# A change to a kernel

A Trainium2 kernel in Tile. Each change is traced through the code before it is run; then its result is given, and at the end why.

## The inputs

From the reference program:

~~~python
D_MODEL = 1024
BATCH = 1
SEQ = 256
DEPTH = 2
GRID_W = 64
CTX_LEN = 256
D_FF = 2816
N_MOD = 9
LN_EPS = 1e-5
S5_WIDTH = 512
S5_GROUP = 16
S5_GROUPS = S5_WIDTH // S5_GROUP
S5_STATE = 64
S5_DT_MIN = 0.001
S5_DT_MAX = 0.1
NA_HEADS = 8
NA_HEAD_DIM = 64
NA_WIDTH = NA_HEADS * NA_HEAD_DIM
WIN_H = 8
WIN_W = 16
CONV_WIDTH = 512
CONV_K = 3
N_BRANCH = 3
BRANCH_WIDTH = 512
COL_U = 0
COL_K = COL_U + S5_WIDTH
COL_V = COL_K + NA_WIDTH
COL_Q = COL_V + NA_WIDTH
COL_Z = COL_Q + NA_WIDTH
COL_B = COL_Z + CONV_WIDTH
COL_C = COL_B + CONV_WIDTH
COL_G = COL_C + CONV_WIDTH
D_IN = COL_G + N_BRANCH * D_MODEL
kernel_name = 'hybrid_s5_natten_shortconv_macaron_trunk'
~~~

The reference program's inputs, by name, type and shape:

~~~text
x: float32 [1, 256, 1024]
c: float32 [1, 1024]
ctx: float32 [1, 256, 1024]
c_ctx: float32 [1024]
w_mod: float32 [2, 1024, 9216]
b_mod: float32 [2, 9216]
ln_g: float32 [2, 3, 1024]
ln_b: float32 [2, 3, 1024]
ffn_wg: float32 [2, 2, 1024, 2816]
ffn_wu: float32 [2, 2, 1024, 2816]
ffn_wd: float32 [2, 2, 2816, 1024]
w_in: float32 [2, 1024, 6656]
s5_lam_re: float32 [2, 2, 32, 64]
s5_lam_im: float32 [2, 2, 32, 64]
s5_log_dt: float32 [2, 2, 32]
s5_b_re: float32 [2, 2, 32, 64, 16]
s5_b_im: float32 [2, 2, 32, 64, 16]
s5_c_re: float32 [2, 2, 32, 16, 64]
s5_c_im: float32 [2, 2, 32, 16, 64]
s5_d: float32 [2, 512]
s5_w_glu: float32 [2, 512, 512]
na_rpb: float32 [2, 8, 15, 31]
conv_w: float32 [2, 3, 512]
w_branch: float32 [2, 3, 512, 1024]
w_out: float32 [2, 1024, 1024]
~~~

## The kernel

This version passes the check below. Parts that the changes do not touch are left out, as marked.

~~~python
import math
from collections import deque
from contextlib import ExitStack
import concourse.bass as bass
import concourse.tile as tile
from concourse import mybir
F32 = mybir.dt.float32
F32R = mybir.dt.float32r
I32 = mybir.dt.int32
AF = mybir.ActivationFunctionType
OP = mybir.AluOpType
PSUM = bass.MemoryType.PSUM
DEPTH = 2
D = 1024
KT = 8
FT = 22
TOK = 512
HALF = {0: slice(0, 256), 1: slice(256, 512)}
ALPHA = (2.0 * DEPTH) ** 0.25
EPS = 1e-5
NEG = -1e30
N_RAW, N_HL, N_BIG, N_SLOT, N_SMALL, N_TINY = 3, 3, 4, 69, 7, 6
class Filler:
    def __init__(self):
        self.q = deque()
        self.debt = 0.0
    def add(self, g):
        self.q.append(g)
    def step(self):
        while self.q:
            try:
                return next(self.q[0])
            except StopIteration:
                self.q.popleft()
        return None
    def fill(self, us):
        self.debt += us
        while self.debt > 0:
            c = self.step()
            if c is None:
                self.debt = 0.0
                return
            self.debt -= c
    def drain(self, upto=None):
        while self.q and (upto is None or upto in self.q):
            self.step()
        self.debt = 0.0
def block_order():
    order = []
    def ffn(l, j):
        for f in range(FT):
            order.append(("wg", l, j, f))
            order.append(("wu", l, j, f))
        for m in range(KT):
            for p in range(3):
                order.append(("wd", l, j, m, p))
# ... lines 57 to 78 left out
def build(tc, nc, A, stop=None, dump=None):
    ctx = ExitStack()
    with ctx:
        _build(ctx, tc, nc, A, stop, dump)
def _build(ctx, tc, nc, A, stop, dump):
    V, S, PE = nc.vector, nc.scalar, nc.tensor
    cst = ctx.enter_context(tc.tile_pool(name="cst", bufs=1))
    ring = ctx.enter_context(tc.tile_pool(name="ring", bufs=1))
    sb = ctx.enter_context(tc.tile_pool(name="sb", bufs=1))
    pp = ctx.enter_context(tc.tile_pool(name="pp", bufs=1, space=PSUM))
    ctx.enter_context(tc.manual_schedule())
    uid = [0]
    def nm(p):
        uid[0] += 1
        return f"{p}_{uid[0]}"
    def slot(name="s", shape=(128, 512), dt=F32):
        return sb.tile(list(shape), dt, name=nm(name), tag="slot", bufs=N_SLOT)
    def small(name="q", shape=(128, 256), dt=F32):
        return sb.tile(list(shape), dt, name=nm(name), tag="small", bufs=N_SMALL)
    def tiny(name="w", n=8):
        return sb.tile([128, n], F32, name=nm(name), tag="tiny", bufs=N_TINY)
    def big(name="b", shape=(128, 1024), dt=F32):
        return ring.tile(list(shape), dt, name=nm(name), tag="big", bufs=N_BIG)
    def bank(name="ps", shape=(128, 512)):
        return pp.tile(list(shape), F32, name=nm(name), tag="ps", bufs=8)
    def const(name, shape, dt=F32, tag=None):
        return cst.tile(list(shape), dt, name=name, tag=tag or name)
    def vtt(o, a, b, op):
        V.tensor_tensor(o, a, b, op=op)
    def stt(o, a, s, b, op0, op1):
        V.scalar_tensor_tensor(o, a, s, b, op0=op0, op1=op1)
    def ts(o, a, s1, s2, op0, op1=None):
        if op1 is None:
            V.tensor_scalar(o, a, s1, None, op0=op0)
        else:
            V.tensor_scalar(o, a, s1, s2, op0=op0, op1=op1)
    def act(o, a, f, **k):
        S.activation(o, a, f, **k)
    def mm(o, l, r, start, stop):
        PE.matmul(o, l, r, start=start, stop=stop)
    def mm3(o, whi, wlo, xhi, xlo, start, stop):
        mm(o, whi, xhi, start, False)
        mm(o, whi, xlo, False, False)
        mm(o, wlo, xhi, False, stop)
    def split(hi, lo, src, scale=None):
        if scale is None:
            act(hi, src, AF.Copy)
            vtt(lo, src, hi.bitcast(F32), OP.subtract)
        else:
            act(hi, src, AF.Copy, scale=scale)
            stt(lo, src, scale, hi.bitcast(F32), OP.mult, OP.subtract)
    F = Filler()
    order = block_order()
    state = {"load": 0, "split": 0, "use": 0}
    raw, hl = {}, {}
    def source(key):
        k = key[0]
        if k in ("wg", "wu"):
# ... lines 137 to 150 left out
    def do_load(i):
        src, n = source(order[i])
        t = ring.tile([128, 1024], F32, name=nm("raw"), tag="raw", bufs=N_RAW)
        nc.sync.dma_start(t[:, :n], src)
        raw[i] = (t, n)
    def do_split(i):
        t, n = raw.pop(i)
        hi = ring.tile([128, 1024], F32R, name=nm("whi"), tag="whi", bufs=N_HL)
        lo = ring.tile([128, 1024], F32R, name=nm("wlo"), tag="wlo", bufs=N_HL)
        split(hi[:, :n], lo[:, :n], t[:, :n])
        hl[i] = (hi.rearrange("p (k c) -> p k c", c=128), lo.rearrange("p (k c) -> p k c", c=128))
    def prefetch(i, sp):
        n = len(order)
        while state["split"] < min(sp, n):
            if state["load"] <= state["split"]:
                do_load(state["load"])
                state["load"] += 1
            do_split(state["split"])
            state["split"] += 1
        while state["load"] < min(state["split"] + N_RAW, n):
            do_load(state["load"])
            state["load"] += 1
    def get(key, held=0):
        i = state["use"]
        assert order[i] == key, (order[i], key)
        state["use"] += 1
        prefetch(i, i - held + N_HL)
        return hl.pop(i)
    cT = const("cT", [128, KT, 2])
    nc.sync.dma_start(cT, A["cT"])
    sc_t = const("sc_t", [128, KT, 2])
    act(sc_t, cT, AF.Silu)
    bmod = const("bmod", [128, DEPTH, 9, KT])
    lng = const("lng", [128, DEPTH, 3, KT])
    lnb = const("lnb", [128, DEPTH, 3, KT])
    alng = const("alng", [128, DEPTH, 3, KT])
    alnb = const("alnb", [128, DEPTH, 3, KT])
    convw = const("convw", [128, DEPTH, 3, 4])
    ident = const("ident", [128, 128])
# ... lines 190 to 196 left out
    modt = {}
    def load_consts():
        for t, n in ((bmod, "bmod"), (lng, "lng"), (lnb, "lnb"), (convw, "convw"), (ident, "ident"),
                     (gmask, "gmask")):
            nc.sync.dma_start(t, A[n])
        ts(alng, lng, ALPHA, None, OP.mult)
        ts(alnb, lnb, ALPHA, None, OP.mult)
    mraw = {}
    def mod_load(l, ch, k):
        t = big("mraw")
        nc.sync.dma_start(t, A["wmod"][l, ch, k])
        mraw[l, ch, k] = t
    def mod_chunk(l, chs):
        seq = [(ch, k) for ch in chs for k in range(KT)]
        mod_load(l, *seq[0])
        mod_load(l, *seq[1])
        for n, (ch, k) in enumerate(seq):
            if k == 0:
                acc = [big("macc") for _ in range(2)]
            t = mraw.pop((l, ch, k))
            for s in range(2):
                c = sc_t[:, k, s:s + 1]
                if k == 0:
                    ts(acc[s], t, c, None, OP.mult)
                else:
                    stt(acc[s], t, c, acc[s], OP.mult, OP.add)
                if s == 1 and n + 2 < len(seq):
                    mod_load(l, *seq[n + 2])
                yield 0.6 if k == 0 else 1.13
            if k == KT - 1:
                yield from mod_sum(l, ch, acc)
    def mod_sum(l, ch, acc):
        yield 0.0
        p = bank("modps")
        for m in range(KT):
            for s in range(2):
                mm(p[:, 2 * m + s:2 * m + s + 1], acc[s][:, m * 128:(m + 1) * 128], ones_c, True, True)
        t = const(f"mod{l}_{ch}", [128, KT, 2])
        vtt(t, p[:, :2 * KT].rearrange("p (m s) -> p m s", s=2),
            bmod[:, l, ch, :, None].to_broadcast([128, KT, 2]), OP.add)
        modt[l, ch] = t
        yield 0.1
    def mod_vectors(l, i, sh, sc, lm):
        a = const(f"hA{l}_{i}", [128, KT, 2])
        b = const(f"hB{l}_{i}", [128, KT, 2])
        g = lng[:, l, i, :, None].to_broadcast([128, KT, 2])
        bb = lnb[:, l, i, :, None].to_broadcast([128, KT, 2])
        stt(a, modt[lm, sc], 1.0, g, OP.add, OP.mult)
        stt(b, modt[lm, sc], 1.0, bb, OP.add, OP.mult)
        vtt(b, b, modt[lm, sh], OP.add)
        return a, b
    ax = [None] * KT
    H = {}
    def new_h():
        for m in range(KT):
            H[m] = (slot("hhi", dt=F32R), slot("hlo", dt=F32R))
    def put_h(m, sl, t, a, b):
        w = sl.stop - sl.start
        hf = slot("hf")
        ts(hf[:, :w], t, a, b, OP.mult, OP.add)
        split(H[m][0][:, sl], H[m][1][:, sl], hf[:, :w])
    class Norm:
        def __init__(self, streams):
            self.streams = streams
            self.lo = min(HALF[s].start for s in streams)
            self.sl = slice(self.lo, TOK)
            self.sd = slot("sd")
            self.sq = slot("sq")
        def evac(self, m, ps, gate, streams):
            for s in streams:
                stt(ax[m][:, HALF[s]], ps[:, HALF[s]], gate[:, m, s:s + 1], ax[m][:, HALF[s]], OP.mult, OP.add)
        def shift(self):
            ps = bank("shift")
            sl = self.sl
            for m in range(4):
                r = slot("rr", dt=F32R)
                act(r[:, sl], ax[m][:, sl], AF.Copy)
                mm(ps[:, sl], ones_r, r[:, sl], m == 0, m == 3)
            for m in range(KT):
                vtt(ax[m][:, sl], ax[m][:, sl], ps[:, sl], OP.subtract)
                if m < 4:
                    self.accumulate(m, sl)
        def accumulate(self, m, sl):
            q = self.sq if m == 0 else slot("sqt")
            act(q[:, sl], ax[m][:, sl], AF.Square)
            if m == 0:
                return
            if m == 1:
                vtt(self.sd[:, sl], ax[0][:, sl], ax[1][:, sl], OP.add)
            else:
                vtt(self.sd[:, sl], self.sd[:, sl], ax[m][:, sl], OP.add)
            vtt(self.sq[:, sl], self.sq[:, sl], q[:, sl], OP.add)
        def stats(self, s):
            base = HALF[s].start
            p = bank("stat")
            for g in range(2):
                c = slice(base + g * 128, base + (g + 1) * 128)
                mm(p[:, g:g + 1], self.sd[:, c], ones_d, True, True)
                mm(p[:, 2 + g:3 + g], self.sq[:, c], ones_d, True, True)
            w = tiny("st", 24)
            de, va, y, u, o = (w[:, 4 * i:4 * i + 2] for i in range(5))
            yi = w[:, 20:22].bitcast(I32)
            V.tensor_copy(de, p[:, 0:2])
            vtt(u, de, de, OP.mult)
            vtt(va, p[:, 2:4], u, OP.subtract)
            ts(va, va, 0.0, EPS, OP.max, OP.add)
            ts(yi, va.bitcast(I32), 1, None, OP.logical_shift_right)
            ts(y.bitcast(I32), yi, -1.0, float(0x5f3759df), OP.mult, OP.add)
            for _ in range(3):
                vtt(u, y, y, OP.mult)
                stt(u, u, -0.5, va, OP.mult, OP.mult)
                stt(y, u, 1.5, y, OP.add, OP.mult)
            vtt(o, de, y, OP.mult)
            b = bank("bc")
            for i, v in enumerate((y, o)):
                for g in range(2):
                    PE.transpose(b[:, i * 256 + g * 128:i * 256 + (g + 1) * 128],
                                 v[:, g:g + 1].to_broadcast([128, 128]), ident)
            return b
        def normal(self, m, s, b):
            sl = HALF[s]
            t = slot("lt")
            vtt(t[:, :256], ax[m][:, sl], b[:, 0:256], OP.mult)
            vtt(t[:, :256], t[:, :256], b[:, 256:512], OP.subtract)
            return t[:, :256]
        def apply(self, l, i, s, b, vec):
            sl = HALF[s]
            for m in range(KT):
                t = self.normal(m, s, b)
                put_h(m, sl, t, vec[0][:, m, s:s + 1], vec[1][:, m, s:s + 1])
                act(ax[m][:, sl], t, AF.Identity, scale=alng[:, l, i, m:m + 1], bias=alnb[:, l, i, m:m + 1])
        def finish(self, l, i, b, out):
            for m in range(KT):
                t = self.normal(m, 1, b)
                y = slot("y")
                ts(y[:, :256], t, lng[:, l, i, m:m + 1], lnb[:, l, i, m:m + 1], OP.mult, OP.add)
                nc.sync.dma_start(out[m * 128:(m + 1) * 128, :], y[:, :256])
    ones_d = const("ones_d", [128, 1])
    V.memset(ones_d, 1.0 / D)
    def span(streams):
        return slice(min(HALF[s].start for s in streams), TOK)
    def product(ps, blk, sl, k0=0, n=KT, total=KT, hsrc=None):
        hsrc = H if hsrc is None else hsrc
        hi, lo = blk
        for k in range(n):
            x = hsrc[k0 + k]
            mm3(ps[:, sl], hi[:, k, :], lo[:, k, :], x[0][:, sl], x[1][:, sl], k0 + k == 0, k0 + k == total - 1)
    def ffn(l, j, streams, rate, halfgate, tail):
        sl = span(streams)
        G = {}
        def gated(f, psg, psu, c):
            if f not in G:
                G[f] = (slot("ghi", dt=F32R), slot("glo", dt=F32R))
            s = slot("silu")
            act(s[:, c], psg[:, c], AF.Silu)
            vtt(s[:, c], s[:, c], psu[:, c], OP.mult)
            split(G[f][0][:, c], G[f][1][:, c], s[:, c])
        for f in range(FT):
            wg = get(("wg", l, j, f))
            psg = bank("psg")
            if f == 0 and len(streams) == 2:
                wu = get(("wu", l, j, f), 1)
                psu = bank("psu")
                for s in streams:
                    product(psg, wg, HALF[s])
                    product(psu, wu, HALF[s])
                    gated(f, psg, psu, HALF[s])
            else:
                product(psg, wg, sl)
                psu = bank("psu")
                wu = get(("wu", l, j, f))
                product(psu, wu, sl)
                gated(f, psg, psu, sl)
            F.fill(rate)
        residual(l, 0 if j == 0 else 2, streams, halfgate, rate,
                 lambda m, p: ("wd", l, j, m, p), (8, 8, 6), G, tail)
    def residual(l, i, streams, gate, rate, key, cuts, src, tail):
        sl = span(streams)
        total = sum(cuts)
        N = Norm(streams)
        for m in range(KT):
            ps = bank("psd")
            blks = []
            if m < KT - 1 or len(streams) == 1:
                k0 = 0
                for p, n in enumerate(cuts):
                    product(ps, get(key(m, p)), sl, k0, n, total, src)
                    k0 += n
                N.evac(m, ps, gate, streams)
                if m == 3:
                    N.shift()
                if m >= 4:
                    N.accumulate(m, sl)
                F.fill(rate)
            else:
                blks = [get(key(m, p), p) for p in range(len(cuts))]
                for s in streams:
                    k0 = 0
                    for p, n in enumerate(cuts):
                        product(ps, blks[p], HALF[s], k0, n, total, src)
                        k0 += n
                    N.evac(m, ps, gate, [s])
                    N.accumulate(m, HALF[s])
                    b = N.stats(s)
                    if s == streams[0]:
                        tail_begin(tail)
                    N.apply(l, i, s, b, tail[1])
        if len(streams) == 1:
            b = N.stats(1)
            if tail is None:
                N.finish(l, i, b, A["out"])
            else:
                tail_begin(tail)
                N.apply(l, i, 1, b, tail[1])
    def tail_begin(tail):
        new_h()
    SP = {}
    def s5_pre(l):
        lam = const(f"lam{l}", [128, 3, 32], tag="lam")
        nc.sync.dma_start(lam, A["slam"][l])
        lr = [const(f"lr{l}_{r}", [128, 32, 5], tag=f"lr{r}") for r in range(2)]
        lv = [const(f"lv{l}_{r}", [128, 32, 4], tag=f"lv{r}") for r in range(2)]
        dec = const(f"dec{l}", [128, 32], tag="dec")
        e4 = const(f"e4{l}", [128, 2, 32], tag="e4")
        fb = const(f"fb{l}", [128, 2, 32], tag="fb")
        SP[l] = dict(lr=lr, lv=lv, dec=dec, e4=e4, fb=fb)
        W = slot("s5w", (128, 16, 32))
        W2 = slot("s5w2", (128, 16, 32))
        w = [W[:, i, :] for i in range(16)] + [W2[:, i, :] for i in range(16)]
        MAGIC = 12582912.0
        def rnd(o, x, s):
            ts(o, x, s, MAGIC, OP.mult, OP.add)
            ts(o, o, MAGIC, None, OP.subtract)
        def expo(o, x, n, r, p):
            rnd(n, x, 1.4426950408889634)
# ... lines 432 to 471 left out
        def sq(o0, o1, x0, x1, t):
            vtt(t, x0, x0, OP.mult)
            vtt(o0, x1, x1, OP.mult)
            vtt(o0, t, o0, OP.subtract)
            stt(o1, x0, 2.0, x1, OP.mult, OP.mult)
        c2, s2, t, l1r, l1i = w[10], w[11], w[12], w[13], w[14]
        sq(c2, s2, cs, sn, t)
        sq(e4[:, 0, :], e4[:, 1, :], c2, s2, t)
        vtt(c2, e4[:, 0, :], e4[:, 0, :], OP.mult)
        vtt(s2, e4[:, 1, :], e4[:, 1, :], OP.mult)
        vtt(c2, c2, s2, OP.add)
        ts(c2, c2, -0.5, 1.5, OP.mult, OP.add)
        vtt(e4, e4, c2[:, None, :].to_broadcast([128, 2, 32]), OP.mult)
        vtt(c2, ea, ea, OP.mult)
        vtt(dec, c2, c2, OP.mult)
        yield 1.2
        vtt(l1r, ea, cs, OP.mult)
        vtt(l1i, ea, sn, OP.mult)
        P = [None, (l1r, l1i)] + [(w[16 + 2 * i], w[17 + 2 * i]) for i in range(3)]
# ... lines 491 to 499 left out
        one, zero = w[22], w[23]
# ... lines 501 to 503 left out
        def cols(x, d):
            return x.rearrange("p (b d g) -> p b d g", d=2, g=2)[:, :, d, :]
# ... lines 506 to 532 left out
    def cmul(o0, o1, a0, a1, b0, b1, t, neg=False):
        vtt(o0, a0, b0, OP.mult)
        vtt(t, a1, b1, OP.mult)
        vtt(o0, o0, t, OP.subtract)
        vtt(o1, a0, b1, OP.mult)
        vtt(t, a1, b0, OP.mult)
        if neg:
            stt(o1, o1, -1.0, t, OP.mult, OP.subtract)
        else:
            vtt(o1, o1, t, OP.add)
    def phasors(l, q, E):
        e4 = SP[l]["e4"]
# ... lines 545 to 556 left out
    def s5(l, U, YT, streams):
        sp = SP[l]
        ctx_out = len(streams) == 2
        c0 = 0 if ctx_out else 64
        E = {}
        part, tabs, work = {}, {}, {}
# ... lines 563 to 582 left out
        def tables(b):
            cols = slice(4 * b, 4 * b + 4)
            bc, bb, bd, vt, t = part.pop(b)
            VT = []
# ... lines 587 to 597 left out
            RC = []
# ... lines 599 to 617 left out
            T = slot("t7", (128, 2, 7, 32))
# ... lines 619 to 624 left out
            L = small("L", (128, 2, 4, 32))
# ... lines 626 to 629 left out
        def states(b):
            m, p0 = b // 2, 2 * (b % 2)
            VT = tabs[b][0]
# ... lines 633 to 650 left out
            M = [slot("M", (128, 4, 128)) for _ in range(2)]
# ... lines 652 to 655 left out
            def scan(s):
                for r in range(2):
                    for c in range(4):
                        if s == 0:
                            init = 0.0
                        else:
                            k = 64 if c < 2 else 127
                            init = M[r][:, c, k:k + 1]
                        V.tensor_tensor_scan(t[2 * r][:, c, 64 * s:64 * s + 64], sp["dec"][:, 4 * b + c:4 * b + c + 1].to_broadcast([128, 64]),
                                             t[2 * r][:, c, 64 * s:64 * s + 64], init, op0=OP.mult, op1=OP.add)
# ... lines 666 to 693 left out
        Y = {}
        def readout(b):
            m = b // 2
            VT, RC, L = tabs.pop(b)
            M = work.pop(b)
# ... lines 699 to 729 left out
    def attention(l, f, kq, Vt, yb, streams, bias):
# ... lines 731 to 770 left out
        def turn(hh, s):
            P = st[hh, s]
# ... lines 773 to 799 left out
        units = [(hh, s) for hh in range(2) for s in streams]
# ... lines 801 to 823 left out
    def bias_load(i=None):
        if not bias_todo:
            return
        i = bias_free[0] if i is None else i
        k = bias_todo.popleft()
        nc.sync.dma_start(bias_tiles[i][:, 256:512], A["bias"][k[0], k[1], k[2]])
        bias_q.append((k, i))
    bias_free = [0]
    def bias_next(*k):
        kk, i = bias_q.popleft()
        assert kk == k
        bias_free[0] = i
        return i
    def mixer(l, streams, gate, tail, rates):
        sl = span(streams)
        two = len(streams) == 2
        full = slice(0, TOK)
        U, YT = {}, {}
        for m in range(4):
            ps = bank("psu")
            product(ps, get(("in", l, m)), full)
            U[m] = slot("U", (128, 4, 128))
            v = ps.rearrange("p (c j) -> p c j", j=4)
            for pl in range(4):
                for j in range(4):
                    S.copy(U[m][32 * j:32 * j + 32, pl, :], v[32 * pl:32 * pl + 32, :, j])
            F.fill(rates[0])
        scan = s5(l, U, YT, streams)
        F.add(scan)
        Vt = {}
        pv = [bank("pvv") for _ in range(4)]
        for p in range(4):
            hi, lo = get(("v", l, p))
            hi, lo = (x.rearrange("p k c -> p (k c)") for x in (hi, lo))
            for k in range(2):
                c = slice(512 * k, 512 * k + 512)
                kk = 2 * p + k
                for t in range(4):
# ... lines 862 to 872 left out
        def advance(n):
            for _ in range(n):
                if not run:
                    return
                try:
                    next(run[0])
                except StopIteration:
                    run.popleft()
# ... lines 881 to 924 left out
        macc, mh = {}, {}
        for br in (2, 1, 0):
# ... lines 927 to 931 left out
            for m in range(KT):
# ... lines 933 to 944 left out
                if br == 0:
                    mh[m] = (slot("mhi", dt=F32R), slot("mlo", dt=F32R))
                    split(mh[m][0][:, sl], mh[m][1][:, sl], macc[m][:, sl])
                F.fill(rates[2])
        residual(l, 1, streams, gate, rates[3], lambda m, p: ("out", l, m), (8,), mh, tail)
    def s5_out(l, YT, sl):
        g, gh = {}, {}
        for m in range(4):
            g[m] = YT[m].rearrange("p c i -> p (c i)")
            act(g[m][:, sl], g[m][:, sl], AF.Gelu_apprx_tanh)
        for m in range(4):
            gh[m] = (slot("gghi", dt=F32R), slot("gglo", dt=F32R))
            split(gh[m][0][:, sl], gh[m][1][:, sl], g[m][:, sl])
        ya = {}
        for m in range(4):
            ps = bank("glu")
            product(ps, get(("glu", l, m)), sl, 0, 4, 4, gh)
            s = slot("gs")
            act(s[:, sl], ps[:, sl], AF.Sigmoid)
            vtt(s[:, sl], s[:, sl], g[m][:, sl], OP.mult)
            ya[m] = (slot("yahi", dt=F32R), slot("yalo", dt=F32R))
            split(ya[m][0][:, sl], ya[m][1][:, sl], s[:, sl])
        return ya
    def run_all(g):
        for _ in g:
            pass
    g0 = mod_chunk(0, (1, 0))
    next(g0)
    load_consts()
    for m in range(KT):
        ax[m] = slot("ax")
        nc.sync.dma_start(ax[m], A["xt"][:, m * TOK:(m + 1) * TOK])
    run_all(g0)
    new_h()
    mod1 = const("mod1", [128, KT, 2])
    ts(mod1, modt[0, 1], 1.0, None, OP.add)
    for s in range(2):
        for m in range(KT):
            put_h(m, HALF[s], ax[m][:, HALF[s]], mod1[:, m, s:s + 1], modt[0, 0][:, m, s:s + 1])
    for m in range(KT):
        act(ax[m], ax[m], AF.Copy, scale=ALPHA)
    for l in range(DEPTH):
        last = l == DEPTH - 1
        if l == 0:
            F.add(mod_chunk(0, (2, 3, 4, 5, 6, 7, 8)))
        F.add(s5_pre(l))
        vec = {}
        hg = {}
        class Late:
            def __init__(self, fn):
                self.fn = fn
            def __getitem__(self, i):
                if i not in (0, 1):
                    raise IndexError
                self.v = getattr(self, "v", None) or self.fn()
                return self.v[i]
        def half_gate(ch):
            t = const(f"hg{l}_{ch}", [128, KT, 2])
            ts(t, modt[l, ch], 0.5, None, OP.mult)
            return t
        class LateGate:
            def __init__(self, fn):
                self.fn = fn
                self.v = None
            def __getitem__(self, i):
                if self.v is None:
                    self.v = self.fn()
                return self.v[i]
        both, one = [0, 1], [1]
        ffn(l, 0, both, 4.0, LateGate(lambda: half_gate(2)),
            (None, Late(lambda: mod_vectors(l, 0, 3, 4, l))))
        F.drain()
        mixer(l, one if last else both, LateGate(lambda: modt[l, 5]),
              (None, Late(lambda: mod_vectors(l, 1, 6, 7, l))), (2.0, 4.0, 4.0, 0.0))
        F.drain()
        if not last:
            F.add(mod_chunk(l + 1, (0, 1, 2, 3, 4, 5, 6, 7, 8)))
            ffn(l, 1, both, 5.0, LateGate(lambda: half_gate(8)),
                (None, Late(lambda: mod_vectors(l, 2, 0, 1, l + 1))))
            F.drain()
        else:
            ffn(l, 1, one, 0.0, LateGate(lambda: half_gate(8)), None)
def arrays_of(np, i):
    f = np.ascontiguousarray
    a = {}
    L = DEPTH
# ... lines 1031 to 1054 left out
    a["wglu"] = f(i["s5_w_glu"].reshape(L, 4, 128, 4, 128).transpose(0, 3, 2, 1, 4).reshape(L, 4, 128, 512))
    a["convw"] = f(i["conv_w"].reshape(L, 3, 4, 128).transpose(3, 0, 1, 2))
    def cols_of(t):
        return t.reshape(L, 2, 8, 2, 2, 64).transpose(0, 4, 5, 2, 1, 3).reshape(L, 128, 32)
    dt = np.broadcast_to(i["s5_log_dt"][..., None], (L, 2, 32, 64))
    a["slam"] = f(np.stack([cols_of(i["s5_lam_re"]), cols_of(i["s5_lam_im"]), cols_of(dt)], axis=2))
    bc = [i["s5_b_re"], i["s5_b_im"], i["s5_c_re"].transpose(0, 1, 2, 4, 3), i["s5_c_im"].transpose(0, 1, 2, 4, 3)]
    bc = np.stack(bc, axis=1).reshape(L, 4, 2, 8, 2, 2, 64, 16)
    a["sbc"] = f(bc.transpose(0, 3, 5, 6, 1, 2, 4, 7).reshape(L, 8, 128, 4, 4, 16))
    sd = np.zeros((L, 8, 32, 2, 32), i["s5_d"].dtype)
    d = i["s5_d"].reshape(L, 8, 2, 32)
# ... lines 1066 to 1068 left out
    row, col = np.arange(4), np.arange(64)
# ... lines 1070 to 1077 left out
    bias = np.full((L, 8, 256, 256), NEG, i["na_rpb"].dtype)
# ... lines 1079 to 1087 left out
def kernel(**inputs):
# ... lines 1089 to 1093 left out
    A = {n: nc.dram_tensor(n, a.shape, mybir.dt.from_np(a.dtype), kind="ExternalInput").ap()
         for n, a in arrays.items()}
    A["out"] = nc.dram_tensor("out", (D, 256), F32, kind="ExternalOutput").ap()
# ... lines 1097 to 1101 left out
~~~

## The check

Each version is built for the chip and then run in the instruction-level simulator with its race detector on. The run must end, and the outputs must be finite and agree with the reference within bounds. A version can fail by a data race, a semaphore race, a deadlock, NaN or inf, wrong values, a read of memory that it has not written, or a refusal by the build. The simulator fills memory that was never written with NaN and refuses most reads of bytes that still belong to an earlier tile. Tile gives a tile its slot at its first write; tiles of one tag take their slots in the order in which the code first writes them, while other ready work may be reordered; a deadlock over slots is found when the kernel is built.

## Change 1, to the kernel above

~~~diff
--- before.py
+++ after.py
@@ -19,7 +19,8 @@
 ALPHA = (2.0 * DEPTH) ** 0.25
 EPS = 1e-5
 NEG = -1e30
-N_RAW, N_HL, N_BIG, N_SLOT, N_SMALL, N_TINY = 3, 3, 4, 69, 7, 6
+N_RAW, N_HL, N_BIG, N_SLOT, N_SMALL, N_TINY = 3, 3, 4, 68, 8, 6
+PAUSE = -1.0
 class Filler:
     def __init__(self):
         self.q = deque()
@@ -37,8 +38,8 @@
         self.debt += us
         while self.debt > 0:
             c = self.step()
-            if c is None:
-                self.debt = 0.0
+            if c is None or c == PAUSE:
+                self.debt = min(self.debt, 4.0) if c else 0.0
                 return
             self.debt -= c
     def drain(self, upto=None):
@@ -153,29 +154,52 @@
         t = ring.tile([128, 1024], F32, name=nm("raw"), tag="raw", bufs=N_RAW)
         nc.sync.dma_start(t[:, :n], src)
         raw[i] = (t, n)
+    def entry_block(key):
+        return (key[0] in ("wg", "wu") and key[3] < 2) or (key[0] == "in" and key[2] < 4)
     def do_split(i):
         t, n = raw.pop(i)
+        if entry_block(order[i]):
+            his, los = [], []
+            for c in range(0, n, 512):
+                hi, lo = slot("ehi", dt=F32R), slot("elo", dt=F32R)
+                split(hi, lo, t[:, c:c + 512])
+                for q in range(4):
+                    his.append(hi[:, 128 * q:128 * q + 128])
+                    los.append(lo[:, 128 * q:128 * q + 128])
+            hl[i] = (his, los)
+            return
         hi = ring.tile([128, 1024], F32R, name=nm("whi"), tag="whi", bufs=N_HL)
         lo = ring.tile([128, 1024], F32R, name=nm("wlo"), tag="wlo", bufs=N_HL)
         split(hi[:, :n], lo[:, :n], t[:, :n])
-        hl[i] = (hi.rearrange("p (k c) -> p k c", c=128), lo.rearrange("p (k c) -> p k c", c=128))
-    def prefetch(i, sp):
+        hl[i] = (hi, lo)
+    def prefetch(i, held, entries=2):
         n = len(order)
-        while state["split"] < min(sp, n):
-            if state["load"] <= state["split"]:
-                do_load(state["load"])
+        while state["split"] < min(i + 8, n):
+            j = state["split"]
+            if entry_block(order[j]):
+                if sum(entry_block(order[q]) for q in range(i, j)) >= entries:
+                    break
+            else:
+                live = held + sum(not entry_block(order[q]) for q in range(i, j))
+                if live >= N_HL:
+                    break
+            if state["load"] <= j:
+                do_load(j)
                 state["load"] += 1
-            do_split(state["split"])
+            do_split(j)
             state["split"] += 1
         while state["load"] < min(state["split"] + N_RAW, n):
             do_load(state["load"])
             state["load"] += 1
-    def get(key, held=0):
+    def get(key, held=0, entries=2):
         i = state["use"]
         assert order[i] == key, (order[i], key)
         state["use"] += 1
-        prefetch(i, i - held + N_HL)
-        return hl.pop(i)
+        prefetch(i, held, entries)
+        hi, lo = hl.pop(i)
+        if isinstance(hi, list) or key[0] == "v":
+            return hi, lo
+        return ([hi[:, 128 * q:128 * q + 128] for q in range(8)], [lo[:, 128 * q:128 * q + 128] for q in range(8)])
     cT = const("cT", [128, KT, 2])
     nc.sync.dma_start(cT, A["cT"])
     sc_t = const("sc_t", [128, KT, 2])
@@ -206,11 +230,12 @@
         t = big("mraw")
         nc.sync.dma_start(t, A["wmod"][l, ch, k])
         mraw[l, ch, k] = t
-    def mod_chunk(l, chs):
-        seq = [(ch, k) for ch in chs for k in range(KT)]
-        mod_load(l, *seq[0])
-        mod_load(l, *seq[1])
-        for n, (ch, k) in enumerate(seq):
+    def mod_chunks(chs):
+        seq = [(l, ch, k) for l, ch in chs for k in range(KT)]
+        mod_load(*seq[0])
+        mod_load(*seq[1])
+        yield PAUSE
+        for n, (l, ch, k) in enumerate(seq):
             if k == 0:
                 acc = [big("macc") for _ in range(2)]
             t = mraw.pop((l, ch, k))
@@ -221,12 +246,12 @@
                 else:
                     stt(acc[s], t, c, acc[s], OP.mult, OP.add)
                 if s == 1 and n + 2 < len(seq):
-                    mod_load(l, *seq[n + 2])
+                    mod_load(*seq[n + 2])
                 yield 0.6 if k == 0 else 1.13
             if k == KT - 1:
                 yield from mod_sum(l, ch, acc)
     def mod_sum(l, ch, acc):
-        yield 0.0
+        yield PAUSE
         p = bank("modps")
         for m in range(KT):
             for s in range(2):
@@ -251,10 +276,11 @@
         for m in range(KT):
             H[m] = (slot("hhi", dt=F32R), slot("hlo", dt=F32R))
     def put_h(m, sl, t, a, b):
-        w = sl.stop - sl.start
-        hf = slot("hf")
-        ts(hf[:, :w], t, a, b, OP.mult, OP.add)
-        split(H[m][0][:, sl], H[m][1][:, sl], hf[:, :w])
+        hf = small("hf")
+        act(hf, t, AF.Identity, scale=a, bias=b)
+        hi, lo = H[m][0][:, sl], H[m][1][:, sl]
+        act(hi, hf, AF.Copy)
+        return lambda: vtt(lo, hf, hi.bitcast(F32), OP.subtract)
     class Norm:
         def __init__(self, streams):
             self.streams = streams
@@ -286,51 +312,70 @@
             else:
                 vtt(self.sd[:, sl], self.sd[:, sl], ax[m][:, sl], OP.add)
             vtt(self.sq[:, sl], self.sq[:, sl], q[:, sl], OP.add)
-        def stats(self, s):
+        def stat_sums(self, s):
             base = HALF[s].start
             p = bank("stat")
             for g in range(2):
                 c = slice(base + g * 128, base + (g + 1) * 128)
                 mm(p[:, g:g + 1], self.sd[:, c], ones_d, True, True)
                 mm(p[:, 2 + g:3 + g], self.sq[:, c], ones_d, True, True)
+            self.p = p
+        def stat_chain(self):
             w = tiny("st", 24)
+            p = self.p
             de, va, y, u, o = (w[:, 4 * i:4 * i + 2] for i in range(5))
             yi = w[:, 20:22].bitcast(I32)
+            self.y, self.o = y, o
             V.tensor_copy(de, p[:, 0:2])
             vtt(u, de, de, OP.mult)
             vtt(va, p[:, 2:4], u, OP.subtract)
+            yield
             ts(va, va, 0.0, EPS, OP.max, OP.add)
+            yield
             ts(yi, va.bitcast(I32), 1, None, OP.logical_shift_right)
+            yield
             ts(y.bitcast(I32), yi, -1.0, float(0x5f3759df), OP.mult, OP.add)
+            yield
             for _ in range(3):
                 vtt(u, y, y, OP.mult)
+                yield
                 stt(u, u, -0.5, va, OP.mult, OP.mult)
+                yield
                 stt(y, u, 1.5, y, OP.add, OP.mult)
+                yield
             vtt(o, de, y, OP.mult)
+        def spread(self):
             b = bank("bc")
-            for i, v in enumerate((y, o)):
+            for i, v in enumerate((self.y, self.o)):
                 for g in range(2):
                     PE.transpose(b[:, i * 256 + g * 128:i * 256 + (g + 1) * 128],
                                  v[:, g:g + 1].to_broadcast([128, 128]), ident)
             return b
         def normal(self, m, s, b):
-            sl = HALF[s]
-            t = slot("lt")
-            vtt(t[:, :256], ax[m][:, sl], b[:, 0:256], OP.mult)
-            vtt(t[:, :256], t[:, :256], b[:, 256:512], OP.subtract)
-            return t[:, :256]
-        def apply(self, l, i, s, b, vec):
-            sl = HALF[s]
+            t = ax[m][:, HALF[s]]
+            vtt(t, t, b[:, 0:256], OP.mult)
+            vtt(t, t, b[:, 256:512], OP.subtract)
+            return t
+        def apply(self, s, b, vec):
+            late = None
             for m in range(KT):
                 t = self.normal(m, s, b)
-                put_h(m, sl, t, vec[0][:, m, s:s + 1], vec[1][:, m, s:s + 1])
-                act(ax[m][:, sl], t, AF.Identity, scale=alng[:, l, i, m:m + 1], bias=alnb[:, l, i, m:m + 1])
+                if late:
+                    late()
+                late = put_h(m, HALF[s], t, vec[0][:, m, s:s + 1], vec[1][:, m, s:s + 1])
+                yield
+            late()
+            yield
+        def rescale(self, l, i, s):
+            for m in range(KT):
+                t = ax[m][:, HALF[s]]
+                act(t, t, AF.Identity, scale=alng[:, l, i, m:m + 1], bias=alnb[:, l, i, m:m + 1])
         def finish(self, l, i, b, out):
             for m in range(KT):
                 t = self.normal(m, 1, b)
-                y = slot("y")
-                ts(y[:, :256], t, lng[:, l, i, m:m + 1], lnb[:, l, i, m:m + 1], OP.mult, OP.add)
-                nc.sync.dma_start(out[m * 128:(m + 1) * 128, :], y[:, :256])
+                y = small("y")
+                ts(y, t, lng[:, l, i, m:m + 1], lnb[:, l, i, m:m + 1], OP.mult, OP.add)
+                nc.sync.dma_start(out[m * 128:(m + 1) * 128, :], y)
     ones_d = const("ones_d", [128, 1])
     V.memset(ones_d, 1.0 / D)
     def span(streams):
@@ -340,89 +385,137 @@
         hi, lo = blk
         for k in range(n):
             x = hsrc[k0 + k]
-            mm3(ps[:, sl], hi[:, k, :], lo[:, k, :], x[0][:, sl], x[1][:, sl], k0 + k == 0, k0 + k == total - 1)
-    def ffn(l, j, streams, rate, halfgate, tail):
+            mm3(ps[:, sl], hi[k], lo[k], x[0][:, sl], x[1][:, sl], k0 + k == 0, k0 + k == total - 1)
+    class Entry:
+        def __init__(self, keys, streams):
+            self.keys, self.streams = keys, streams
+        def begin(self):
+            new_h()
+            self.ps = [bank("en") for _ in self.keys]
+            self.blk = [get(k, 0, 4 - n) for n, k in enumerate(self.keys)]
+        def part(self, s, ks):
+            sl = HALF[s]
+            for k in ks:
+                for ps, (hi, lo) in zip(self.ps, self.blk):
+                    mm3(ps[:, sl], hi[k], lo[k], H[k][0][:, sl], H[k][1][:, sl], k == 0, k == KT - 1)
+    def ffn_entry(l, j, streams):
+        return Entry([("wg", l, j, 0), ("wu", l, j, 0), ("wg", l, j, 1), ("wu", l, j, 1)], streams)
+    def in_entry(l):
+        return Entry([("in", l, m) for m in range(4)], [0, 1])
+    def ffn(l, j, streams, entry, rates, halfgate, tail):
         sl = span(streams)
         G = {}
-        def gated(f, psg, psu, c):
-            if f not in G:
-                G[f] = (slot("ghi", dt=F32R), slot("glo", dt=F32R))
+        def gated(f, psg, psu):
+            G[f] = (slot("ghi", dt=F32R), slot("glo", dt=F32R))
             s = slot("silu")
-            act(s[:, c], psg[:, c], AF.Silu)
-            vtt(s[:, c], s[:, c], psu[:, c], OP.mult)
-            split(G[f][0][:, c], G[f][1][:, c], s[:, c])
-        for f in range(FT):
-            wg = get(("wg", l, j, f))
+            act(s[:, sl], psg[:, sl], AF.Silu)
+            vtt(s[:, sl], s[:, sl], psu[:, sl], OP.mult)
+            split(G[f][0][:, sl], G[f][1][:, sl], s[:, sl])
+        gated(0, *entry.ps[0:2])
+        gated(1, *entry.ps[2:4])
+        for f in range(2, FT):
             psg = bank("psg")
-            if f == 0 and len(streams) == 2:
-                wu = get(("wu", l, j, f), 1)
-                psu = bank("psu")
-                for s in streams:
-                    product(psg, wg, HALF[s])
-                    product(psu, wu, HALF[s])
-                    gated(f, psg, psu, HALF[s])
-            else:
-                product(psg, wg, sl)
-                psu = bank("psu")
-                wu = get(("wu", l, j, f))
-                product(psu, wu, sl)
-                gated(f, psg, psu, sl)
-            F.fill(rate)
-        residual(l, 0 if j == 0 else 2, streams, halfgate, rate,
-                 lambda m, p: ("wd", l, j, m, p), (8, 8, 6), G, tail)
-    def residual(l, i, streams, gate, rate, key, cuts, src, tail):
+            product(psg, get(("wg", l, j, f)), sl)
+            psu = bank("psu")
+            product(psu, get(("wu", l, j, f)), sl)
+            gated(f, psg, psu)
+            F.fill(rates[0])
+        return residual(l, 0 if j == 0 else 2, streams, halfgate, rates[1],
+                        lambda m, p: ("wd", l, j, m, p), (8, 8, 6), G, 1, tail)
+    def residual(l, i, streams, gate, rate, key, cuts, src, n_tail, tail):
         sl = span(streams)
         total = sum(cuts)
         N = Norm(streams)
-        for m in range(KT):
+        if len(streams) == 1:
+            n_tail = 0
+        k0s = [sum(cuts[:p]) for p in range(len(cuts))]
+        for m in range(KT - n_tail):
             ps = bank("psd")
-            blks = []
-            if m < KT - 1 or len(streams) == 1:
-                k0 = 0
+            for p, n in enumerate(cuts):
+                product(ps, get(key(m, p)), sl, k0s[p], n, total, src)
+            N.evac(m, ps, gate, streams)
+            if m == 3:
+                N.shift()
+            if m >= 4:
+                N.accumulate(m, sl)
+            F.fill(rate)
+        entry = tail[0] if tail else None
+        if n_tail:
+            units = []
+            pss = {m: bank("psd") for m in range(KT - n_tail, KT)}
+            for m in range(KT - n_tail, KT):
                 for p, n in enumerate(cuts):
-                    product(ps, get(key(m, p)), sl, k0, n, total, src)
-                    k0 += n
-                N.evac(m, ps, gate, streams)
-                if m == 3:
-                    N.shift()
-                if m >= 4:
-                    N.accumulate(m, sl)
-                F.fill(rate)
-            else:
-                blks = [get(key(m, p), p) for p in range(len(cuts))]
-                for s in streams:
-                    k0 = 0
-                    for p, n in enumerate(cuts):
-                        product(ps, blks[p], HALF[s], k0, n, total, src)
-                        k0 += n
-                    N.evac(m, ps, gate, [s])
+                    units.append((m, p, n, get(key(m, p), len(units))))
+            def part(u, s, ks=None):
+                m, p, n, blk = units[u]
+                lo, hi = ks or (0, n)
+                product(pss[m], (blk[0][lo:], blk[1][lo:]), HALF[s], k0s[p] + lo, hi - lo, total, src)
+                if p == len(cuts) - 1 and hi == n:
+                    N.evac(m, pss[m], gate, [s])
                     N.accumulate(m, HALF[s])
-                    b = N.stats(s)
-                    if s == streams[0]:
-                        tail_begin(tail)
-                    N.apply(l, i, s, b, tail[1])
-        if len(streams) == 1:
-            b = N.stats(1)
-            if tail is None:
-                N.finish(l, i, b, A["out"])
-            else:
-                tail_begin(tail)
-                N.apply(l, i, 1, b, tail[1])
-    def tail_begin(tail):
-        new_h()
+            c, x = streams
+            for u in range(3):
+                part(u, c)
+            part(0, x)
+            N.stat_sums(c)
+            prefetch(state["use"], 2, 4)
+            for _ in N.stat_chain():
+                pass
+            part(1, x)
+            n = units[2][2]
+            part(2, x, (0, n // 2))
+            b = N.spread()
+            ap = N.apply(c, b, tail[1])
+            entry.begin()
+            next(ap)
+            next(ap)
+            part(2, x, (n // 2, n))
+            next(ap)
+            entry.part(c, range(0, 3))
+            N.stat_sums(x)
+            for n, _ in enumerate(N.stat_chain()):
+                if n % 2:
+                    next(ap, None)
+            for _ in ap:
+                pass
+            entry.part(c, range(3, 6))
+            b = N.spread()
+            entry.part(c, range(6, 8))
+            for _ in N.apply(x, b, tail[1]):
+                pass
+            entry.part(x, range(8))
+            N.rescale(l, i, c)
+            N.rescale(l, i, x)
+            return entry
+        N.stat_sums(1)
+        for _ in N.stat_chain():
+            pass
+        b = N.spread()
+        if tail is None:
+            N.finish(l, i, b, A["out"])
+            return None
+        entry.begin()
+        for _ in N.apply(1, b, tail[1]):
+            pass
+        entry.part(1, range(8))
+        N.rescale(l, i, 1)
+        return entry
     SP = {}
-    def s5_pre(l):
-        lam = const(f"lam{l}", [128, 3, 32], tag="lam")
-        nc.sync.dma_start(lam, A["slam"][l])
-        lr = [const(f"lr{l}_{r}", [128, 32, 5], tag=f"lr{r}") for r in range(2)]
-        lv = [const(f"lv{l}_{r}", [128, 32, 4], tag=f"lv{r}") for r in range(2)]
-        dec = const(f"dec{l}", [128, 32], tag="dec")
-        e4 = const(f"e4{l}", [128, 2, 32], tag="e4")
-        fb = const(f"fb{l}", [128, 2, 32], tag="fb")
-        SP[l] = dict(lr=lr, lv=lv, dec=dec, e4=e4, fb=fb)
-        W = slot("s5w", (128, 16, 32))
-        W2 = slot("s5w2", (128, 16, 32))
-        w = [W[:, i, :] for i in range(16)] + [W2[:, i, :] for i in range(16)]
+    NS = 32 * DEPTH
+    def s5_pre():
+        lam = slot("lam", (128, 3, NS))
+        nc.sync.dma_start(lam, A["slam"])
+        lr = [const(f"lr{r}", [128, NS, 5]) for r in range(2)]
+        lv = [const(f"lv{r}", [128, NS, 4]) for r in range(2)]
+        dec = const("dec", [128, NS])
+        e4 = const("e4", [128, 2, NS])
+        fb = const("fb", [128, 2, NS])
+        for l in range(DEPTH):
+            c = slice(32 * l, 32 * l + 32)
+            SP[l] = dict(lr=[t[:, c] for t in lr], lv=[t[:, c] for t in lv], dec=dec[:, c], e4=e4[:, :, c],
+                         fb=fb[:, :, c])
+        W = [slot("s5w", (128, 8, NS)) for _ in range(4)]
+        w = [W[i // 8][:, i % 8, :] for i in range(32)]
         MAGIC = 12582912.0
         def rnd(o, x, s):
             ts(o, x, s, MAGIC, OP.mult, OP.add)
@@ -481,7 +574,7 @@
         vtt(s2, e4[:, 1, :], e4[:, 1, :], OP.mult)
         vtt(c2, c2, s2, OP.add)
         ts(c2, c2, -0.5, 1.5, OP.mult, OP.add)
-        vtt(e4, e4, c2[:, None, :].to_broadcast([128, 2, 32]), OP.mult)
+        vtt(e4, e4, c2[:, None, :].to_broadcast([128, 2, NS]), OP.mult)
         vtt(c2, ea, ea, OP.mult)
         vtt(dec, c2, c2, OP.mult)
         yield 1.2
@@ -834,27 +927,24 @@
         assert kk == k
         bias_free[0] = i
         return i
-    def mixer(l, streams, gate, tail, rates):
+    def mixer(l, streams, entry, gate, tail, rates):
         sl = span(streams)
         two = len(streams) == 2
         full = slice(0, TOK)
         U, YT = {}, {}
         for m in range(4):
-            ps = bank("psu")
-            product(ps, get(("in", l, m)), full)
+            ps = entry.ps[m]
             U[m] = slot("U", (128, 4, 128))
             v = ps.rearrange("p (c j) -> p c j", j=4)
             for pl in range(4):
                 for j in range(4):
                     S.copy(U[m][32 * j:32 * j + 32, pl, :], v[32 * pl:32 * pl + 32, :, j])
-            F.fill(rates[0])
         scan = s5(l, U, YT, streams)
         F.add(scan)
         Vt = {}
         pv = [bank("pvv") for _ in range(4)]
         for p in range(4):
             hi, lo = get(("v", l, p))
-            hi, lo = (x.rearrange("p k c -> p (k c)") for x in (hi, lo))
             for k in range(2):
                 c = slice(512 * k, 512 * k + 512)
                 kk = 2 * p + k
@@ -946,7 +1036,7 @@
                     mh[m] = (slot("mhi", dt=F32R), slot("mlo", dt=F32R))
                     split(mh[m][0][:, sl], mh[m][1][:, sl], macc[m][:, sl])
                 F.fill(rates[2])
-        residual(l, 1, streams, gate, rates[3], lambda m, p: ("out", l, m), (8,), mh, tail)
+        return residual(l, 1, streams, gate, rates[3], lambda m, p: ("out", l, m), (8,), mh, 3, tail)
     def s5_out(l, YT, sl):
         g, gh = {}, {}
         for m in range(4):
@@ -968,62 +1058,80 @@
     def run_all(g):
         for _ in g:
             pass
-    g0 = mod_chunk(0, (1, 0))
-    next(g0)
+    def first_mod():
+        for ch in (1, 0):
+            for k in range(KT):
+                for c in range(2):
+                    t = slot("mw")
+                    (nc.sync, nc.scalar)[c].dma_start(t, A["wmod"][0, ch, k][:, 512 * c:512 * c + 512])
+                    mraw[ch, k, c] = t
+        for m in range(KT):
+            ax[m] = slot("ax")
+            nc.scalar.dma_start(ax[m], A["xt"][:, m * TOK:(m + 1) * TOK])
+        for ch in (1, 0):
+            row = big("mrow")
+            ps = [bank("mps") for _ in range(2)]
+            for k in range(KT):
+                for c in range(2):
+                    mm(ps[c][0:2, :], sc_t[:, k, :], mraw.pop((ch, k, c)), k == 0, k == KT - 1)
+            for c in range(2):
+                S.copy(row[0:2, 512 * c:512 * c + 512], ps[c][0:2, :])
+            p = bank("mtp")
+            for m in range(KT):
+                mm(p[:, 2 * m:2 * m + 2], row[0:2, m * 128:(m + 1) * 128], ident[0:2, 0:2], True, True)
+            t = const(f"mod0_{ch}", [128, KT, 2])
+            vtt(t, p[:, :2 * KT].rearrange("p (m s) -> p m s", s=2),
+                bmod[:, 0, ch, :, None].to_broadcast([128, KT, 2]), OP.add)
+            modt[0, ch] = t
+    class Late:
+        def __init__(self, fn):
+            self.fn, self.v = fn, None
+        def __getitem__(self, i):
+            if self.v is None:
+                self.v = self.fn()
+            return self.v[i]
+    def half_gate(l, ch):
+        t = const(f"hg{l}_{ch}", [128, KT, 2])
+        ts(t, modt[l, ch], 0.5, None, OP.mult)
+        return t
+    both, one = [0, 1], [1]
     load_consts()
-    for m in range(KT):
-        ax[m] = slot("ax")
-        nc.sync.dma_start(ax[m], A["xt"][:, m * TOK:(m + 1) * TOK])
-    run_all(g0)
-    new_h()
+    F.add(s5_pre())
+    first_mod()
+    F.drain()
+    prefetch(0, 0, 4)
+    entry = ffn_entry(0, 0, both)
+    entry.begin()
     mod1 = const("mod1", [128, KT, 2])
     ts(mod1, modt[0, 1], 1.0, None, OP.add)
-    for s in range(2):
+    for s in both:
+        late = None
         for m in range(KT):
-            put_h(m, HALF[s], ax[m][:, HALF[s]], mod1[:, m, s:s + 1], modt[0, 0][:, m, s:s + 1])
+            last = put_h(m, HALF[s], ax[m][:, HALF[s]], mod1[:, m, s:s + 1], modt[0, 0][:, m, s:s + 1])
+            if late:
+                late()
+            late = last
+        late()
+        entry.part(s, range(KT))
     for m in range(KT):
         act(ax[m], ax[m], AF.Copy, scale=ALPHA)
+    F.add(mod_chunks([(0, ch) for ch in range(2, 9)] + [(1, 0), (1, 1)]))
     for l in range(DEPTH):
         last = l == DEPTH - 1
-        if l == 0:
-            F.add(mod_chunk(0, (2, 3, 4, 5, 6, 7, 8)))
-        F.add(s5_pre(l))
-        vec = {}
-        hg = {}
-        class Late:
-            def __init__(self, fn):
-                self.fn = fn
-            def __getitem__(self, i):
-                if i not in (0, 1):
-                    raise IndexError
-                self.v = getattr(self, "v", None) or self.fn()
-                return self.v[i]
-        def half_gate(ch):
-            t = const(f"hg{l}_{ch}", [128, KT, 2])
-            ts(t, modt[l, ch], 0.5, None, OP.mult)
-            return t
-        class LateGate:
-            def __init__(self, fn):
-                self.fn = fn
-                self.v = None
-            def __getitem__(self, i):
-                if self.v is None:
-                    self.v = self.fn()
-                return self.v[i]
-        both, one = [0, 1], [1]
-        ffn(l, 0, both, 4.0, LateGate(lambda: half_gate(2)),
-            (None, Late(lambda: mod_vectors(l, 0, 3, 4, l))))
+        rates = (5.5, 8.0)
+        entry = ffn(l, 0, both, entry, rates, Late(lambda: half_gate(l, 2)),
+                    (in_entry(l), Late(lambda: mod_vectors(l, 0, 3, 4, l))))
         F.drain()
-        mixer(l, one if last else both, LateGate(lambda: modt[l, 5]),
-              (None, Late(lambda: mod_vectors(l, 1, 6, 7, l))), (2.0, 4.0, 4.0, 0.0))
+        streams = one if last else both
+        entry = mixer(l, streams, entry, Late(lambda: modt[l, 5]),
+                      (ffn_entry(l, 1, streams), Late(lambda: mod_vectors(l, 1, 6, 7, l))), (2.0, 4.0, 4.0, 0.0))
         F.drain()
         if not last:
-            F.add(mod_chunk(l + 1, (0, 1, 2, 3, 4, 5, 6, 7, 8)))
-            ffn(l, 1, both, 5.0, LateGate(lambda: half_gate(8)),
-                (None, Late(lambda: mod_vectors(l, 2, 0, 1, l + 1))))
-            F.drain()
+            F.add(mod_chunks([(1, ch) for ch in range(2, 9)]))
+            entry = ffn(l, 1, both, entry, rates, Late(lambda: half_gate(l, 8)),
+                        (ffn_entry(l + 1, 0, both), Late(lambda: mod_vectors(l, 2, 0, 1, l + 1))))
         else:
-            ffn(l, 1, one, 0.0, LateGate(lambda: half_gate(8)), None)
+            ffn(l, 1, one, entry, rates, Late(lambda: half_gate(l, 8)), None)
 def arrays_of(np, i):
     f = np.ascontiguousarray
     a = {}
@@ -1057,7 +1165,8 @@
     def cols_of(t):
         return t.reshape(L, 2, 8, 2, 2, 64).transpose(0, 4, 5, 2, 1, 3).reshape(L, 128, 32)
     dt = np.broadcast_to(i["s5_log_dt"][..., None], (L, 2, 32, 64))
-    a["slam"] = f(np.stack([cols_of(i["s5_lam_re"]), cols_of(i["s5_lam_im"]), cols_of(dt)], axis=2))
+    lam = np.stack([cols_of(i["s5_lam_re"]), cols_of(i["s5_lam_im"]), cols_of(dt)], axis=2)
+    a["slam"] = f(lam.transpose(1, 2, 0, 3).reshape(128, 3, 32 * L))
     bc = [i["s5_b_re"], i["s5_b_im"], i["s5_c_re"].transpose(0, 1, 2, 4, 3), i["s5_c_im"].transpose(0, 1, 2, 4, 3)]
     bc = np.stack(bc, axis=1).reshape(L, 4, 2, 8, 2, 2, 64, 16)
     a["sbc"] = f(bc.transpose(0, 3, 5, 6, 1, 2, 4, 7).reshape(L, 8, 128, 4, 4, 16))
~~~

### Trace

1. Hunks in order.
- Pools: tag "slot" 69 to 68, "small" 7 to 8; `PAUSE` added and handled in `fill`.
- Weight ring: `entry_block` blocks are split into "slot" tiles (four per 1024-column block) instead of whi/wlo; `prefetch` and `get` count held blocks and entry blocks.
- `mod_chunks` spans layers and yields PAUSE.
- `put_h` moves hf to "small" and returns a deferred write of lo.
- `Norm` is cut into `stat_sums`, `stat_chain`, `spread`, `apply` and `rescale` (`stat_chain` and `apply` are generators); `normal` works in place on ax.
- `Entry`: four "en" banks and four blocks. ffn and mixer take the entry's banks; `residual` has a new interleaved tail.
- `s5_pre`: both layers at once, width 64. `first_mod`: PE version with 32 "mw" slots and loads on two queues. `slam` layout changed to match.

2. SBUF size. "slot" gives back 2048 bytes, "small" adds 1024. lr grows by 2×640, lv by 2×512, dec 128, e4 256, fb 256, and the lam const of 384 goes: +2560. Net is 2048 fewer, 1024 and 2560 more, or +1536 bytes per partition. The total cannot be formed from the printed lines.

3. `first_mod`: does every operand have a writer? `mm(ps[c][0:2, :], sc_t[:, k, :], mraw...)` has K=128, M=2, N=512: one bank. `row[0:2, ...]` is written by `S.copy` in two halves before `mm(p[:, 2*m:2*m+2], row[0:2, ...], ident[0:2, 0:2], ...)`, K=2, M=128, N=2. `ident` and `bmod` are loaded in `load_consts()`, called before. Slots: 32 mw + 8 ax = 40, then `F.drain()` adds lam and four W: 45. Within 68. Part of s5_pre is left out; its printed names have writers.

4. The filler. Does a PAUSE leave `modt` short? A chunk costs 0.6·2 + 1.13·14 + 0.1 ≈ 17.1. The first ffn fills 20 times 5.5, about 110, losing at most 1.5 per PAUSE, so several chunks finish and `modt[0,2]` to `modt[0,4]` exist when the gate and tail ask. `F.drain()` afterwards empties the queue, so (0,5) to (1,1) exist for the next stages. Closed.

5. Ring whi with N_HL=3. In the ffn tail, `get(key(m, p), len(units))` runs with held 0, 1, 2; for held 2 with nothing ahead, live is 2 and the block is split. `prefetch(state["use"], 2, 4)` comes after `part(0, x)`, so unit 0 is free; it splits the last two entries and one further block. `entry.begin()` then calls `get(k, 0, 4)`: live=1, so two more blocks are split, the second needing unit 2's slot. Unit 2 is still read by `part(2, x, (n // 2, n))`, written later. Is that a cycle? The PE's work up to that read needs stat_chain (already on the vector queue ahead), G and unit 2. Nothing there waits for the blocked split. No cycle.

6. Slots in the first ffn's tail: 8 ax + 44 G + sd + sq = 54. With entries=2, 8 more: 62 plus a passing sqt. The four-entry prefetch would make 70, yet `part(0, x)` has already finished with G[0] to G[7], 16 slots. H's 16 slots come after `part(1, x)` frees 16 more. Fits.

7. PSUM in that tail: one psd, stat, bc and four en: 7; a second stat makes 8, and a second bc takes a bank already released. With n_tail=3, psd 0 and 1 are evacuated before the en banks are first written. Fits.

8. The deferred lo. `put_h` writes hi at once and returns `lambda: vtt(lo, hf, hi.bitcast(F32), OP.subtract)`. Who calls it before the matmuls? In `apply`, the loop is: normal(m); `if late: late()`; `late = put_h(m...)`; `yield`. By hand:
- first `next(ap)`: normal 0, hi[0]; lo[0] pending.
- second: normal 1, lo[0] written, hi[1]; lo[1] pending.
- third: normal 2, lo[1] written, hi[2]; lo[2] pending.
The tail has `next(ap)` twice after `entry.begin()`, then `part(2, x, (n // 2, n))`, then one `next(ap)`: three in all. The next line is `entry.part(c, range(0, 3))`.

9. `Entry.part` runs k=0, 1, 2 and for each passes `H[k][0][:, sl], H[k][1][:, sl]` to `mm3`, whose second matmul is `mm(o, whi, xlo, False, False)`. For k=2, xlo is `H[2][1][:, 0:256]`. Has anything written it? `new_h()` in `entry.begin()` rebinds H to fresh tiles, so the earlier lo is another tile. Stream x has not been applied. The write of lo[2] is emitted only by the fourth `next(ap)`, which comes inside the second stat_chain loop (`if n % 2: next(ap, None)`), after the matmuls in program order. A dependency tracker that goes by program order sees the read as having no producer, and the later vtt as a write after it. The tile has no slot either, since that is given at the first write.

10. Do the other uses share this? The start calls `late()` after the m loop, before `entry.part(s, range(KT))`. The x stream and the single-stream path exhaust `apply` first, whose last `late()` completes lo[7]. `entry.part(c, range(3, 6))` follows `for _ in ap: pass`. Only k=2 of stream c is early, on four matmuls in every two-stream tail, starting with the first ffn of layer 0.

11. In-place `normal` and `rescale`: hf's read of t precedes `rescale` in program order, and ax's next readers come later. Closed by the order of `N.rescale` after all `entry.part` calls.

12. Weighing. The early read in step 9 is certain on every schedule, because it is in the program's order rather than in timing. It should show as a read of a tile not yet written. Next likely forms are the builder failing over a slotless tile or NaN from unfilled memory. The forecast is the unwritten read.

Verdict before the run: it reads memory that it has not written, or goes out of bounds (chance of passing: 4 in 100).

### Result

The version read memory that it had not written, or went out of bounds.

~~~text
RuntimeError: Attempt to read data for sbuf tensor hlo_564_3481 (id: 532) accessed memory that's potentially conflicting with
  - glo_166_979 (line 96, 
~~~

## Trying a fix

Step 9 found this fault: `hlo_564_3481` is an H lo tile read before its write. The bytes in conflict still belong to `glo_166_979`, a lo tile of G. The message is cut after line 96. A repair must place k=2's matmuls after the deferred write.

~~~diff
--- before.py
+++ after.py
@@ -472,5 +472,5 @@
             part(2, x, (n // 2, n))
             next(ap)
-            entry.part(c, range(0, 3))
+            entry.part(c, range(0, 2))
             N.stat_sums(x)
             for n, _ in enumerate(N.stat_chain()):
@@ -479,5 +479,5 @@
             for _ in ap:
                 pass
-            entry.part(c, range(3, 6))
+            entry.part(c, range(2, 6))
             b = N.spread()
             entry.part(c, range(6, 8))
~~~

Three advances of `ap` have written lo[0] and lo[1], so the first part reads only finished tiles; k=2 joins the part that follows the exhausted generator. Each k from 0 to 7 still occurs once and in order, with the same start and stop. No tile, bank or vector instruction is added or moved. What remains is a fault the first one hid, in values or in left-out lines that use the changed layouts. Chance of passing: 87 in 100.

The patched version passed the check.

The run confirms that `range(0, 2)` and `range(2, 6)` clear the unwritten read for the simulator; the patched version was not run on a chip. The patch cures the order. It moves the k=2 matmuls of stream c from before `N.stat_sums(x)` to after the loops that exhaust `ap`, and keeps the rest of the change. Writing lo at once in `put_h` would also mend it, but would lose the deferral. No run tested a single hunk alone.

## Why change 1 failed

The check's own rule decides: a tile gets its slot at its first write, and most reads of bytes that still belong to an earlier tile are refused, this matmul's among them. Before the change `put_h` wrote both halves through `split`, and `apply` ran its whole loop before the next product. A chip would be harmed: the code puts the matmul before the write, nothing makes it wait, and stale bytes would enter the sum; that error's size was not run.

The trace in hindsight. Steps 8 and 9 decided it, and step 10 rightly confined it to block 2 of stream c. Recounted and holding: the +1536 bytes of step 2, the 45 slots of step 3, about 17.1 per chunk in step 4, and 54, 62 and 70 slots in step 6.

Step 5 rests partly on `block_order`, which is partly left out, for what follows the entry blocks. Step 3 leaves part of `s5_pre` open. The patched version, which only moves k=2 to the later part, settles these doubts: about space and cycles over slots at the build, and about missing writers for the simulator only. The run showed no second fault.

To carry over. When a generator defers part of each item's writes by one trip, count its advances before every consumer: a consumer of blocks 0 to n-1 needs n+1 advances, not n.
